# A change to a kernel

A Trainium2 kernel in Tile for eight cores. Each change is traced through the code before it is run; then its result is given, and at the end why.

## The inputs

From the reference program:

~~~python
D_MODEL = 1024
BATCH = 1
SEQ = 512
DEPTH = 2
N_EVEN = (DEPTH + 1) // 2
N_ODD = DEPTH // 2
D_FF = 2816
POOL_WINDOWS = (2, 4, 8, 16)
POOL_GROUPS = len(POOL_WINDOWS)
POOL_DIM = D_MODEL // 2
POOL_GROUP_DIM = POOL_DIM // POOL_GROUPS
MLA_HEADS = 8
QK_NOPE_DIM = D_MODEL // 16
QK_ROPE_DIM = D_MODEL // 32
QK_HEAD_DIM = QK_NOPE_DIM + QK_ROPE_DIM
V_HEAD_DIM = D_MODEL // 16
Q_LORA_RANK = 3 * D_MODEL // 8
KV_LORA_RANK = D_MODEL // 4
ROPE_THETA = 10000.0
Q_BLOCK = 128
MIX_IN_EVEN = POOL_DIM + Q_LORA_RANK + KV_LORA_RANK + QK_ROPE_DIM
MIX_OUT_EVEN = POOL_DIM + MLA_HEADS * V_HEAD_DIM
CONV_DIM = D_MODEL
CONV_WIDTH = 3
NORM_EPS = 1e-6
kernel_name = "hybrid_pool_mla_shortconv_macaron"
_drawn_inputs = setup_float32
def setup_float32(seed: int = 0) -> dict:
    key = jax.random.key(0)
    ks = iter(jax.random.split(key, 32))
    def dense(shape, fan_in):
        return jax.random.normal(next(ks), shape, jnp.float32) * (fan_in ** -0.5)
    def gain(shape):
        return 1.0 + 0.05 * jax.random.normal(next(ks), shape, jnp.float32)
    return {
        "x": jax.random.normal(next(ks), (BATCH, SEQ, D_MODEL), jnp.float32),
        "ffn1_norm": gain((DEPTH, D_MODEL)),
        "ffn1_w_gate": dense((DEPTH, D_MODEL, D_FF), D_MODEL),
        "ffn1_w_up": dense((DEPTH, D_MODEL, D_FF), D_MODEL),
        "ffn1_w_down": dense((DEPTH, D_FF, D_MODEL), D_FF),
        "mix_norm": gain((DEPTH, D_MODEL)),
        "ffn2_norm": gain((DEPTH, D_MODEL)),
        "ffn2_w_gate": dense((DEPTH, D_MODEL, D_FF), D_MODEL),
        "ffn2_w_up": dense((DEPTH, D_MODEL, D_FF), D_MODEL),
        "ffn2_w_down": dense((DEPTH, D_FF, D_MODEL), D_FF),
        "a_w_in": dense((N_EVEN, D_MODEL, MIX_IN_EVEN), D_MODEL),
        "a_q_a_norm": gain((N_EVEN, Q_LORA_RANK)),
        "a_w_q_up": dense((N_EVEN, Q_LORA_RANK, MLA_HEADS * QK_HEAD_DIM), Q_LORA_RANK),
        "a_kv_a_norm": gain((N_EVEN, KV_LORA_RANK)),
        "a_w_kv_up": dense((N_EVEN, KV_LORA_RANK, MLA_HEADS * (QK_NOPE_DIM + V_HEAD_DIM)), KV_LORA_RANK),
        "a_q_head_norm": gain((N_EVEN, QK_HEAD_DIM)),
        "a_k_head_norm": gain((N_EVEN, QK_HEAD_DIM)),
        "a_w_pool": dense((N_EVEN, POOL_GROUPS, POOL_GROUP_DIM, POOL_GROUP_DIM), POOL_GROUP_DIM),
        "a_pool_scale": gain((N_EVEN, POOL_DIM)),
        "a_w_out": dense((N_EVEN, MIX_OUT_EVEN, D_MODEL), MIX_OUT_EVEN),
        "c_w_in": dense((N_ODD, D_MODEL, 3 * CONV_DIM), D_MODEL),
        "c_conv_w": dense((N_ODD, CONV_WIDTH, CONV_DIM), CONV_WIDTH),
        "c_w_out": dense((N_ODD, CONV_DIM, D_MODEL), CONV_DIM),
    }
def setup_float32(seed=0):
    import zlib
    import numpy as np
    out = dict(_drawn_inputs(seed))
    spreads = {}
    factors = {'a_q_a_norm': 8.0,
     'a_kv_a_norm': 5.918,
     'a_q_head_norm': 8.0,
     'a_k_head_norm': 8.0,
     'ffn2_norm': 7.751,
     'a_pool_scale': 7.855}
    for name, (base, spread) in spreads.items():
        noise = np.random.default_rng([zlib.crc32(name.encode()), seed]).standard_normal(out[name].shape)
        drawn = base * np.exp(spread * noise) if base else spread * noise
        out[name] = __import__('jax').numpy.asarray(drawn.astype(out[name].dtype))
    for name, factor in factors.items():
        out[name] = (out[name] * factor).astype(out[name].dtype)
    return out
def setup_inputs():
    return {k: jnp.asarray(v).astype(jnp.bfloat16) for k, v in setup_float32(0).items()}
~~~

## The kernel

This version passes the check below.

~~~python
import numpy as np
import ml_dtypes
import concourse.bass as bass
import concourse.tile as tile
from concourse import mybir
from concourse.expressions_rust import smin
BF = mybir.dt.bfloat16
HF = mybir.dt.float16
F32 = mybir.dt.float32
I32 = mybir.dt.int32
ALU = mybir.AluOpType
ACTF = mybir.ActivationFunctionType
AX = mybir.AxisListType
G8 = [list(range(8))]
ALL = ("core_a", "core_b", "hbm")
D = 1024
S = 512
NB = 4
T = S // NB
TO = T // 8
NT = T // 128
FFS = 352
EPS = 1e-6
LEAD = 4.0
FP = 384
U = T / 256.0
def input_shard_spec():
    col = (None, None, ALL)
    return {
        "ffn1_w_gate": col, "ffn1_w_up": col, "ffn1_w_down": (None, ALL, None),
        "ffn2_w_gate": col, "ffn2_w_up": col, "ffn2_w_down": (None, ALL, None),
        "a_w_q_up": col, "a_w_kv_up": col,
        "a_w_pool": (None, ("core_a", "core_b"), None, "hbm"),
        "a_pool_scale": (None, ALL),
        "c_conv_w": col,
        "c_w_out": (None, ALL, None),
    }
def _tables():
    bf = ml_dtypes.bfloat16
    pos = np.arange(S, dtype=np.float32)
    inv = (10000.0 ** (-np.arange(0, 32, 2, dtype=np.float32) / 32)).astype(np.float32)
    ang = pos[:, None] * inv[None, :]
    cos, sin = np.cos(ang).T, np.sin(ang).T
    rot = np.zeros((128, S // 128, 2, 32), np.float32)
    for t in range(S // 128):
        c, sn = cos.T[t * 128:(t + 1) * 128], sin.T[t * 128:(t + 1) * 128]
        rot[:, t, 0, 0:16], rot[:, t, 0, 16:32] = c, c
        rot[:, t, 1, 0:16], rot[:, t, 1, 16:32] = -sn, sn
    ident = np.eye(128, dtype=np.float32)
    q = np.arange(128)
    mask = np.where(q[None, :] <= q[:, None], 0.0, -1e30).astype(np.float32)
    band = np.zeros((4, 128, 3, 128), np.float32)
    for g, w in enumerate((2, 4, 8, 16)):
        for to in range(128):
            for ti in range(max(0, to - w + 1), to + 1):
                band[g, ti, 0, to] += 1.0 / min(to + 1, w)
                band[g, ti, 1, to] += 1.0 / w
            band[g, to, 0, to] -= 1.0
            band[g, to, 1, to] -= 1.0
            for ti in range(to - w + 1, 0):
                band[g, 128 + ti, 2, to] += 1.0 / w
    sel = np.zeros((128, 2, 32), np.float32)
    for i in range(32):
        sel[96 + i, 0, i] = 1.0
        sel[96 + i, 1, (i + 16) % 32] = 1.0
    cc = np.zeros((128, 8), np.float32)
    cc[:, 0] = 1.0 / 384
    cc[:, 1] = 1.0 / 256
    cb = np.concatenate([ident, mask, sel.reshape(128, 64), cc,
                         np.full((128, 128), 1.0 / D, np.float32)], axis=1)
    return (rot.reshape(128, -1), cb.astype(bf), ident,
            band.reshape(4 * 128, 384).astype(bf))
def kernel(tc, ins, outs):
    nc = tc.nc
    out = outs[0]
    V, A, PE, P, SP = nc.vector, nc.scalar, nc.tensor, nc.gpsimd, nc.sync
    t_rot, t_cb, t_id, t_band = _tables()
    d_rot = nc.inline_tensor(t_rot, name="t_rot")
    d_cb = nc.inline_tensor(t_cb, name="t_cb")
    d_id = nc.inline_tensor(t_id, name="t_id")
    d_band = nc.inline_tensor(t_band, name="t_band")
    from contextlib import ExitStack
    with ExitStack() as es:
        const = es.enter_context(tc.sbuf_pool(name="const", bufs=1))
        wp = es.enter_context(tc.sbuf_pool(name="wp", bufs=4))
        act = es.enter_context(tc.sbuf_pool(name="act", bufs=4))
        ex = es.enter_context(tc.sbuf_pool(name="ex", bufs=4))
        ps = es.enter_context(tc.psum_pool(name="ps", bufs=2))
        warm = const.tile([128, 1], F32, name="warm")
        V.memset(warm[:], 0.0)
        A.activation(out=warm[:], in_=warm[:], func=ACTF.Tanh)
        xt = []
        cb = const.tile([128, t_cb.shape[1]], BF, name="cb")
        def load_x(i):
            t = act.tile([128, D], BF, name="xtok", bufs=4)
            SP.dma_start(out=t[:], in_=ins["x"][0, i * 128:(i + 1) * 128, :])
            xt.append(t)
        W = {}
        paced = []
        def load(dst, src, after=None):
            if after is not None:
                V.tensor_copy(out=dst[tuple([slice(0, 1)] * len(dst.shape))], in_=after)
            SP.dma_start(out=dst, in_=src)
        def load_ffn(idx, pieces=2):
            l, f = divmod(idx, 2)
            n = "ffn%d" % (f + 1)
            st = 8 // pieces
            jobs = []
            for nm in ("gate", "up"):
                w = wp.tile([128, 8, FP], BF, name="w_" + nm)
                P.memset(w[:, :, FFS:], 0.0)
                src = ins[n + "_w_" + nm][l].rearrange("(k p) f -> p k f", p=128)
                for i in range(pieces):
                    jobs.append((w[:, i * st:(i + 1) * st, 0:FFS], src[:, i * st:(i + 1) * st, :]))
                W[idx, nm] = w
            w = wp.tile([128, 3, D], BF, name="w_down")
            src = ins[n + "_w_down"][l]
            jobs.append((w[:, 0:2, :], src[0:256, :].rearrange("(k p) f -> p k f", p=128)))
            jobs.append((w[0:96, 2, :], src[256:352, :]))
            W[idx, "down"] = w
            return jobs
        A.dma_start(out=cb[:], in_=d_cb[:, :])
        zz = const.tile([128, 512], BF, name="zz")
        V.memset(zz[:], 0.0)
        wz = ps.tile([128, 512], F32, name="g")
        for i in range(10):
            PE.matmul(wz[:], lhsT=zz[:, 0:128], rhs=zz[:], start=True, stop=True)
        load_x(0)
        load_x(1)
        gains_raw = const.tile([48, 128], BF, name="gains_raw")
        for j, nm in enumerate(("ffn1_norm", "mix_norm", "ffn2_norm")):
            A.dma_start(out=gains_raw[j * 16:(j + 1) * 16, :],
                        in_=ins[nm][:, :].rearrange("l (k p) -> (l k) p", p=128))
        for j in load_ffn(0):
            load(*j)
        load_x(2)
        load_x(3)
        pid = SP.partition_id()
        xo = const.tile([NB * TO, D], BF, name="xo")
        for b in range(NB):
            SP.dma_start(out=xo[b * TO:(b + 1) * TO, :], in_=ins["x"][0, bass.ds(pid * TO + b * T, TO), :])
        ident = cb[:, 0:128]
        identh = const.tile([128, 128], HF, name="identh")
        P.tensor_copy(out=identh[:], in_=ident)
        maskb = cb[:, 128:256]
        sel = cb[:, 256:320]
        ccol = cb[:, 320:328]
        onesm = cb[:, 328:456]
        g_ps = ps.tile([128, 48], BF, name="m")
        PE.transpose(g_ps[:], gains_raw[:], ident[0:48, 0:48])
        gains = const.tile([128, 3, 2, 8], F32, name="gains")
        V.tensor_copy(out=gains[:].rearrange("p a b c -> p (a b c)"), in_=g_ps[:])
        def gain(which, l):
            return gains[:, which, l, :]
        win = ins["a_w_in"][0].rearrange("(k p) f -> p k f", p=128)
        w_lat = const.tile([128, 8, 128], BF, name="w_lat")
        w_u = const.tile([128, 8, 128], BF, name="w_u")
        lat_off = smin(512 + pid * 128, 1184 - 128)
        SP.dma_start(out=w_lat[:], in_=win[:, :, bass.ds(lat_off, 128)])
        SP.dma_start(out=w_u[:], in_=win[:, :, bass.ds((pid // 2) * 128, 128)])
        w_q = const.tile([128, 3, 128], HF, name="w_q")
        wqr = const.tile([128, 3, 96], BF, name="wqr")
        SP.dma_start(out=wqr[:], in_=ins["a_w_q_up"][0].rearrange("(k p) f -> p k f", p=128))
        w_kv = const.tile([128, 2, 128], HF, name="w_kv")
        wkr = const.tile([128, 2, 128], BF, name="wkr")
        SP.dma_start(out=wkr[:], in_=ins["a_w_kv_up"][0].rearrange("(k p) f -> p k f", p=128))
        gl = const.tile([128, 5], BF, name="gl")
        SP.dma_start(out=gl[:, 0:3], in_=ins["a_q_a_norm"][0].rearrange("(k p) -> p k", p=128), allow_slow_non_contiguous=True)
        SP.dma_start(out=gl[:, 3:5], in_=ins["a_kv_a_norm"][0].rearrange("(k p) -> p k", p=128), allow_slow_non_contiguous=True)
        gh = const.tile([128, 2, 96], BF, name="gh")
        for j, nm in enumerate(("a_q_head_norm", "a_k_head_norm")):
            SP.dma_start(out=gh[:, j, :], in_=ins[nm][0:1, :].partition_broadcast(128).rearrange("p o d -> p (o d)"))
        psc = const.tile([64, 1], BF, name="psc")
        SP.dma_start(out=psc[:], in_=ins["a_pool_scale"][0].rearrange("(p o) -> p o", o=1), allow_slow_non_contiguous=True)
        rot = const.tile([128, S // 128, 2, 32], F32, name="rot")
        SP.dma_start(out=rot[:].rearrange("p a b c -> p (a b c)"), in_=d_rot[:, :])
        band = const.tile([128, 3, 128], BF, name="band")
        SP.dma_start(out=band[:], in_=d_band[bass.ds((pid // 2) * 128, 128), :].rearrange("p (a b) -> p a b", a=3))
        w_pool = const.tile([128, 64], BF, name="w_pool")
        SP.dma_start(out=w_pool[:], in_=ins["a_w_pool"][0, 0])
        w_out = const.tile([128, D], BF, name="w_out")
        SP.dma_start(out=w_out[0:64, :], in_=ins["a_w_out"][0, bass.ds(pid * 64, 64), :])
        SP.dma_start(out=w_out[64:128, :], in_=ins["a_w_out"][0, bass.ds(pid * 64 + 512, 64), :])
        glf = const.tile([128, 5], F32, name="glf")
        gqk = const.tile([128, 64], F32, name="gqk")
        gr = const.tile([128, 2, 2, 32], F32, name="gr")
        rt = const.tile([128, 2, S // 128, 2, 32], F32, name="rt")
        pscf = const.tile([64, 1], F32, name="pscf")
        xres = []
        utok = const.tile([128, 4, 64], HF, name="utok")
        kT = const.tile([96, S], HF, name="kT")
        vtok = const.tile([128, 4, 64], BF, name="vtok")
        cu = const.tile([128, S + 2], F32, name="cu")
        def prep():
            P.memset(cu[:, 0:2], 0.0)
            P.tensor_copy(out=glf[:], in_=gl[:])
            for k in range(3):
                P.tensor_scalar(out=w_q[:, k, 0:96], in0=wqr[:, k, :], scalar1=glf[:, k:k + 1], scalar2=None, op0=ALU.mult)
            P.tensor_copy(out=w_q[:, :, 96:112], in_=w_q[:, :, 80:96])
            P.tensor_copy(out=w_q[:, :, 112:128], in_=w_q[:, :, 64:80])
            for k in range(2):
                P.tensor_scalar(out=w_kv[:, k, :], in0=wkr[:, k, :], scalar1=glf[:, 3 + k:4 + k], scalar2=None, op0=ALU.mult)
            P.tensor_copy(out=pscf[:], in_=psc[:])
            c = float(96 ** -0.5)
            P.tensor_tensor(out=gqk[:], in0=gh[:, 0, 0:64], in1=gh[:, 1, 0:64], op=ALU.mult)
            P.tensor_scalar(out=gqk[:], in0=gqk[:], scalar1=c, scalar2=None, op0=ALU.mult)
            P.tensor_copy(out=gr[:, :, 0, :], in_=gh[:, :, 64:96])
            P.tensor_copy(out=gr[:, :, 1, 0:16], in_=gh[:, :, 80:96])
            P.tensor_copy(out=gr[:, :, 1, 16:32], in_=gh[:, :, 64:80])
            P.tensor_scalar(out=gr[:, 0], in0=gr[:, 0], scalar1=c, scalar2=None, op0=ALU.mult)
            for j in range(2):
                for t in range(S // 128):
                    P.tensor_tensor(out=rt[:, j, t], in0=rot[:, t], in1=gr[:, j], op=ALU.mult)
        CW = {}
        def load_conv():
            cin = ins["c_w_in"][0].rearrange("(k p) (j f) -> p k j f", p=128, j=3)
            cw = const.tile([128, 8, 3, 128], BF, name="cw")
            co = const.tile([128, D], BF, name="co")
            cvb = const.tile([128, 3], BF, name="cvb")
            SP.dma_start(out=cvb[:], in_=ins["c_conv_w"][0].rearrange("j p -> p j"), allow_slow_non_contiguous=True)
            cv = const.tile([128, 3], F32, name="cv")
            P.tensor_copy(out=cv[:], in_=cvb[:])
            CW.update(cw=cw, co=co, cv=cv)
            return [(cw[:, :, j, :], cin[:, :, j, bass.ds(pid * 128, 128)]) for j in range(3)] + [(co[:], ins["c_w_out"][0])]
        def rsqrt(dst, src, shape, tag):
            y = act.tile(shape, F32, name="rq_y" + tag)
            a = act.tile(shape, F32, name="rq_a" + tag)
            ix = tuple([slice(None)] * len(shape))
            V.tensor_scalar(out=y[ix].bitcast(I32), in0=src.bitcast(I32), scalar1=-0.5, scalar2=float(0x5F111077),
                            op0=ALU.mult, op1=ALU.add)
            V.tensor_tensor(out=a[ix], in0=y[ix], in1=y[ix], op=ALU.mult)
            V.tensor_tensor(out=a[ix], in0=a[ix], in1=src, op=ALU.mult)
            V.scalar_tensor_tensor(out=a[ix], in0=a[ix], scalar=-2.2533052, in1=a[ix], op0=ALU.add, op1=ALU.mult)
            V.scalar_tensor_tensor(out=dst, in0=a[ix], scalar=2.28251879, in1=y[ix], op0=ALU.add, op1=ALU.mult)
        def a2a(b, y):
            r = ex.tile([128, 8, 8 * TO], HF, name="recv")
            with tc.collective(replica_groups=G8, shared_outs=[r[:]], sems=1, stream="s%d" % b) as cc:
                inc = cc.remote_dma_broadcast_einops(r[:], y[:].rearrange("p s c t -> p s (c t)"),
                                                     remote_sem=cc.sems[0], rearrange="R P S F -> S P R F")
                cc.wait_inc(cc.sems[0], inc, acquire=[r[:]])
            return r
        def ag(b, src, shape, name, bufs=4):
            r = ex.tile(shape, BF if name == "fin" else HF, name=name, bufs=bufs)
            with tc.collective(replica_groups=G8, shared_outs=[r[:]], sems=1, stream="s%d" % b) as cc:
                inc = cc.remote_dma_broadcast_einops(r[:], src, remote_sem=cc.sems[0], repeat="R P F -> S P R F")
                cc.wait_inc(cc.sems[0], inc, acquire=[r[:]])
            return r
        def project(b, ktiles):
            y = ex.tile([128, 8, 8, TO], HF, name="ysend")
            for cp in range(2):
                yp = ps.tile([128, 4, T], F32, name="y")
                for j in range(4):
                    c = 4 * cp + j
                    for i, (w, rhs) in enumerate(ktiles):
                        PE.matmul(yp[:, j, :], lhsT=w(c), rhs=rhs, start=i == 0, stop=i == len(ktiles) - 1)
                o = y[:, :, 4 * cp:4 * cp + 4, :].rearrange("p s c t -> p c s t")
                i_ = yp[:].rearrange("p c (s t) -> p c s t", t=TO)
                A.activation(out=o, in_=i_, func=ACTF.Copy)
                if cp == 0:
                    yield 4 * len(ktiles) * 0.134 * U, 0.0, False
            r = a2a(b, y)
            yield 4 * len(ktiles) * 0.134 * U, 3.5, True
            return r
        def reduce_norm(b, recv, scale, g, norm=True):
            sp = ps.tile([128, 8 * TO], F32, name="m")
            for s in range(8):
                PE.matmul(sp[:], lhsT=ident, rhs=recv[:, s, :], start=s == 0, stop=s == 7)
            x = xres[b]
            xf = x[:].rearrange("p c t -> p (c t)")
            V.scalar_tensor_tensor(out=xf, in0=sp[:], scalar=scale, in1=xf, op0=ALU.mult, op1=ALU.add)
            for _ in range(2):
                if paced:
                    load(*paced.pop(0), after=xf[0:1, 0:1])
            if not norm:
                yield 1.1 * U, 0.8, True
                return None
            sq = act.tile([128, 8, TO], BF, name="sq")
            A.activation(out=sq[:].rearrange("p c t -> p (c t)"), in_=xf, func=ACTF.Square)
            xg = act.tile([128, 8, TO], F32, name="xg")
            V.tensor_tensor(out=xg[:], in0=x[:], in1=g.unsqueeze(2).to_broadcast([128, 8, TO]), op=ALU.mult)
            yield 1.1 * U, 1.2, True
            mp = ps.tile([128, TO], F32, name="m")
            for c in range(8):
                PE.matmul(mp[:], lhsT=onesm, rhs=sq[:, c, :], start=c == 0, stop=c == 7)
            ms = act.tile([128, TO], F32, name="ms")
            V.tensor_scalar(out=ms[:], in0=mp[:], scalar1=EPS, scalar2=None, op0=ALU.add)
            rs = act.tile([128, TO], F32, name="rs")
            rsqrt(rs[:], ms[:], [128, TO], "n")
            hn = act.tile([128, 8, TO], HF, name="hn")
            V.tensor_tensor(out=hn[:], in0=xg[:], in1=rs[:].unsqueeze(1).to_broadcast([128, 8, TO]), op=ALU.mult)
            r = ag(b, hn[:].rearrange("p c t -> p (c t)"), [128, 8, 8 * TO], "hnall")
            yield 0.25, 4.5, False
            v = r[:].rearrange("p s (k t) -> p s k t", t=TO)
            return lambda k, lo=0, n=8: v[:, lo:lo + n, k, :]
        def ffn(b, idx, hn):
            h = act.tile([128, 3, T], BF, name="h")
            wg, wu, wd = W[idx, "gate"], W[idx, "up"], W[idx, "down"]
            gp = ps.tile([128, 3, T], F32, name="g")
            up = ps.tile([128, 3, T], F32, name="u")
            for w, p in ((wg, gp), (wu, up)):
                for t in range(3):
                    for k in range(8):
                        PE.matmul(p[:, t, :], lhsT=w[:, k, t * 128:(t + 1) * 128], rhs=hn(k), start=k == 0, stop=k == 7)
                    if t < 2 or p is gp:
                        yield 1.07 * U, 0.0, False
            th = act.tile([128, 3, T], F32, name="th", bufs=2)
            A.activation(out=th[:], in_=gp[:], func=ACTF.Tanh, scale=0.5)
            V.scalar_tensor_tensor(out=th[:], in0=th[:], scalar=1.0, in1=gp[:], op0=ALU.add, op1=ALU.mult)
            V.tensor_tensor(out=h[:], in0=th[:], in1=up[:], op=ALU.mult)
            yield 1.07 * U, 1.5, False
            kt = [(lambda c, t=t, M=M: wd[:M, t, c * 128:(c + 1) * 128], h[:M, t, :]) for t, M in enumerate((128, 128, 96))]
            return (yield from project(b, kt))
        def mixer_a(b, hn):
            lp = ps.tile([128, T], F32, name="g")
            for k in range(8):
                PE.matmul(lp[:], lhsT=w_lat[:, k, :], rhs=hn(k), start=k == 0, stop=k == 7)
            ls = act.tile([128, T], HF, name="ls")
            A.activation(out=ls[:], in_=lp[:], func=ACTF.Copy)
            L = ag(b, ls[:], [128, 8, T], "lat")
            yield 1.07 * U, 0.0, False
            up = ps.tile([128, T], F32, name="u")
            for k in range(8):
                PE.matmul(up[:], lhsT=w_u[:, k, :], rhs=hn(k), start=k == 0, stop=k == 7)
            ut = act.tile([128, T], HF, name="ut")
            V.tensor_copy(out=ut[:], in_=up[:])
            yield 1.07 * U, 0.6, False
            wp_ = ps.tile([128, NT, 64], F32, name="y")
            for tt in range(NT):
                PE.matmul(wp_[:, tt, :], lhsT=ut[:, tt * 128:(tt + 1) * 128], rhs=w_pool[:], start=True, stop=True)
            V.tensor_copy(out=utok[:, b * NT:(b + 1) * NT, :], in_=wp_[:])
            yield 0.1, 0.6, False
            po = ps.tile([64, T], F32, name="u")
            for tt in range(NT):
                gi = b * NT + tt
                o = po[:, tt * 128:(tt + 1) * 128]
                PE.matmul(o, lhsT=utok[:, gi, :], rhs=band[:, 0 if gi == 0 else 1, :], start=True, stop=gi == 0)
                if gi:
                    PE.matmul(o, lhsT=utok[:, gi - 1, :], rhs=band[:, 2, :], start=False, stop=True)
            cat = act.tile([128, T], BF, name="cat")
            V.tensor_scalar(out=cat[0:64, :], in0=po[:], scalar1=pscf[:], scalar2=None, op0=ALU.mult)
            yield 0.15, 2.0, False
            sqL = act.tile([128, 5, T], BF, name="sqL", bufs=2)
            A.activation(out=sqL[:], in_=L[:, 0:5, :], func=ACTF.Square)
            qT = act.tile([96, T], HF, name="qT")
            fq = []
            for tt in range(NT):
                ts = slice(tt * 128, (tt + 1) * 128)
                gi = b * NT + tt
                kp = ps.tile([128, 192], F32, name="y")
                for j in range(2):
                    PE.matmul(kp[:, 0:128], lhsT=L[:, 3 + j, ts], rhs=w_kv[:, j, :], start=j == 0, stop=j == 1)
                PE.matmul(kp[:, 128:192], lhsT=L[:, 5, ts], rhs=sel, start=True, stop=True)
                qp = ps.tile([128, 128], F32, name="u")
                for k in range(3):
                    PE.matmul(qp[:], lhsT=L[:, k, ts], rhs=w_q[:, k, :], start=k == 0, stop=k == 2)
                acc = act.tile([128, 3], F32, name="acc")
                jk = act.tile([128, 96], BF, name="jk")
                c = float(96 ** -0.5)
                A.activation(out=jk[:, 0:64], in_=kp[:, 0:64], func=ACTF.Square, scale=c, accum_out=acc[:, 0:1])
                A.activation(out=jk[:, 64:96], in_=kp[:, 128:160], func=ACTF.Square, scale=c, accum_out=acc[:, 1:2])
                jq = act.tile([128, 96], BF, name="jq")
                A.activation(out=jq[:], in_=qp[:, 0:96], func=ACTF.Square, scale=c, accum_out=acc[:, 2:3])
                qt = act.tile([128, 96], HF, name="qt")
                q2 = act.tile([128, 2, 32], F32, name="q2")
                V.tensor_tensor(out=q2[:], in0=qp[:, 64:128].rearrange("p (a c) -> p a c", a=2), in1=rt[:, 0, gi], op=ALU.mult)
                V.tensor_tensor(out=qt[:, 0:64], in0=qp[:, 0:64], in1=gqk[:], op=ALU.mult)
                V.tensor_tensor(out=qt[:, 64:96], in0=q2[:, 0, :], in1=q2[:, 1, :], op=ALU.add)
                yield 0.55, 0.8, True
                sp = ps.tile([128, 2], F32, name="m")
                for k in range(3):
                    PE.matmul(sp[:, 0:1], lhsT=sqL[:, k, ts], rhs=ccol[:, 0:1], start=k == 0, stop=k == 2)
                for j in range(2):
                    PE.matmul(sp[:, 1:2], lhsT=sqL[:, 3 + j, ts], rhs=ccol[:, 1:2], start=j == 0, stop=j == 1)
                X = act.tile([128, 3], F32, name="X")
                F = act.tile([128, 4], F32, name="F")
                e = act.tile([128, 2], F32, name="e")
                V.tensor_scalar(out=e[:], in0=sp[:], scalar1=EPS, scalar2=None, op0=ALU.add)
                V.scalar_tensor_tensor(out=X[:, 1:2], in0=acc[:, 1:2], scalar=EPS, in1=e[:, 1:2], op0=ALU.add, op1=ALU.mult)
                V.scalar_tensor_tensor(out=X[:, 0:1], in0=e[:, 0:1], scalar=EPS, in1=acc[:, 2:3], op0=ALU.mult, op1=ALU.add)
                V.tensor_tensor(out=X[:, 1:2], in0=X[:, 1:2], in1=acc[:, 0:1], op=ALU.add)
                V.tensor_copy(out=X[:, 2:3], in_=e[:, 1:2])
                rsqrt(F[:, 0:3], X[:], [128, 3], "c")
                V.scalar_tensor_tensor(out=F[:, 3:4], in0=F[:, 1:2], scalar=F[:, 2:3], in1=X[:, 2:3], op0=ALU.mult, op1=ALU.mult)
                kt = act.tile([128, 96], HF, name="kt")
                k2 = act.tile([128, 2, 32], F32, name="k2")
                V.scalar_tensor_tensor(out=k2[:], in0=kp[:, 128:192].rearrange("p (a c) -> p a c", a=2), scalar=F[:, 3:4],
                                       in1=rt[:, 1, gi], op0=ALU.mult, op1=ALU.mult)
                V.tensor_tensor(out=kt[:, 64:96], in0=k2[:, 0, :], in1=k2[:, 1, :], op=ALU.add)
                A.activation(out=kt[:, 0:64], in_=kp[:, 0:64], func=ACTF.Copy, scale=F[:, 1:2])
                A.activation(out=vtok[:, gi, :], in_=kp[:, 64:128], func=ACTF.Copy, scale=F[:, 2:3])
                fq.append(F)
                yield 0.2, 3.2, True
                tq = ps.tile([96, 2, 128], HF, name="m")
                PE.transpose(tq[:, 0, :], qt[:], identh[:])
                PE.transpose(tq[:, 1, :], kt[:], identh[:])
                V.tensor_copy(out=qT[:, ts], in_=tq[:, 0, :])
                V.tensor_copy(out=kT[:, gi * 128:(gi + 1) * 128], in_=tq[:, 1, :])
                yield 0.15, 0.6, True
            ap_ = ps.tile([128, T], F32, name="m")
            pts = []
            for tt in range(NT):
                gi = b * NT + tt
                n = gi + 1
                sc = ps.tile([128, n * 128], F32, name="g")
                qs = qT[:, tt * 128:(tt + 1) * 128]
                PE.matmul(sc[:], lhsT=qs, rhs=kT[:, 0:n * 128], start=True, stop=False)
                PE.matmul(sc[:, gi * 128:], lhsT=ident, rhs=maskb, start=False, stop=True)
                nm = act.tile([128, 4], F32, name="nm")
                V.reduce_max(out=nm[:, 0:1], in_=sc[:], axis=AX.X)
                V.scalar_tensor_tensor(out=nm[:, 1:2], in0=nm[:, 0:1], scalar=-1.0, in1=fq[tt][:, 0:1], op0=ALU.mult, op1=ALU.mult)
                pe = act.tile([128, n * 128], BF, name="pe", bufs=3)
                A.activation(out=pe[:], in_=sc[:], func=ACTF.Exp, bias=nm[:, 1:2], scale=fq[tt][:, 0:1], accum_out=nm[:, 2:3])
                V.reciprocal(nm[:, 3:4], nm[:, 2:3])
                dg = act.tile([128, 128], BF, name="dg", bufs=3)
                V.tensor_scalar(out=dg[:], in0=ident, scalar1=nm[:, 3:4], scalar2=None, op0=ALU.mult)
                pts.append((pe, dg, n))
                yield 0.15 * n, 0.0 if tt < NT - 1 else 1.8, True
            for tt in range(NT):
                pe, dg, n = pts[tt]
                pt = ps.tile([128, n, 128], F32, name="u")
                for j in range(n):
                    PE.matmul(pt[:, j, :], lhsT=pe[:, j * 128:(j + 1) * 128], rhs=dg[:], start=True, stop=True)
                pb = act.tile([128, n, 128], BF, name="pb", bufs=2)
                if tt % 2:
                    V.tensor_copy(out=pb[:], in_=pt[:])
                else:
                    A.activation(out=pb[:], in_=pt[:], func=ACTF.Copy)
                pts[tt] = (pb, n)
            yield 0.4, 0.6, True
            for tt in range(NT):
                pb, n = pts[tt]
                for j in range(n):
                    PE.matmul(ap_[64:128, tt * 128:(tt + 1) * 128], lhsT=vtok[:, j, :], rhs=pb[:, j, :],
                              start=j == 0, stop=j == n - 1)
            A.activation(out=cat[64:128, :], in_=ap_[64:128, :], func=ACTF.Copy)
            yield 0.4, 0.5, True
            return (yield from project(b, [(lambda c: w_out[:, c * 128:(c + 1) * 128], cat[:])]))
        def mixer_c(b, hn):
            if b == 0:
                pass
            cw, co, cv = CW["cw"], CW["co"], CW["cv"]
            pt = []
            for j, tag in ((1, "g"), (2, "u"), (0, "g")):
                p = ps.tile([128, T], F32, name=tag)
                for k in range(8):
                    PE.matmul(p[:], lhsT=cw[:, k, j, :], rhs=hn(k), start=k == 0, stop=k == 7)
                pt.append(p)
                yield 1.07 * U, 0.0 if j else 1.5, False
            gcs = act.tile([128, T], F32, name="gcs")
            A.activation(out=gcs[:], in_=pt[0][:], func=ACTF.Copy)
            o = 2 + b * T
            V.tensor_tensor(out=cu[:, o:o + T], in0=gcs[:], in1=pt[1][:], op=ALU.mult)
            yc = act.tile([128, T], F32, name="yc")
            V.tensor_scalar(out=yc[:], in0=cu[:, o - 2:o - 2 + T], scalar1=cv[:, 0:1], scalar2=None, op0=ALU.mult)
            V.scalar_tensor_tensor(out=yc[:], in0=cu[:, o - 1:o - 1 + T], scalar=cv[:, 1:2], in1=yc[:], op0=ALU.mult, op1=ALU.add)
            V.scalar_tensor_tensor(out=yc[:], in0=cu[:, o:o + T], scalar=cv[:, 2:3], in1=yc[:], op0=ALU.mult, op1=ALU.add)
            zc = act.tile([128, T], BF, name="zc")
            V.tensor_tensor(out=zc[:], in0=yc[:], in1=pt[2][:], op=ALU.mult)
            return (yield from project(b, [(lambda c: co[:, c * 128:(c + 1) * 128], zc[:])]))
        def start(b):
            hn0 = act.tile([128, 8, T], HF, name="hn0", bufs=2)
            for tt in range(NT):
                x = xt[b * NT + tt]
                junk = act.tile([128, D], BF, name="junk", bufs=1)
                ss = act.tile([128, 2], F32, name="ss")
                if tt % 2 == 0:
                    A.activation(out=junk[:], in_=x[:], func=ACTF.Square, accum_out=ss[:, 0:1])
                else:
                    V.tensor_tensor_reduce(out=junk[:], in0=x[:], in1=x[:], op0=ALU.mult, op1=ALU.add,
                                           scale=1.0, scalar=0.0, accum_out=ss[:, 0:1])
                V.tensor_scalar(out=ss[:, 0:1], in0=ss[:, 0:1], scalar1=1.0 / D, scalar2=EPS, op0=ALU.mult, op1=ALU.add)
                rsqrt(ss[:, 1:2], ss[:, 0:1], [128, 1], "s")
                dx = act.tile([128, 128], HF, name="dx")
                V.tensor_scalar(out=dx[:], in0=ident, scalar1=ss[:, 1:2], scalar2=None, op0=ALU.mult)
                for h2, tag in ((0, "u"), (1, "y")):
                    tp = ps.tile([128, 4, 128], F32, name=tag)
                    for k in range(4):
                        kk = h2 * 4 + k
                        PE.matmul(tp[:, k, :], lhsT=x[:, kk * 128:(kk + 1) * 128], rhs=dx[:], start=True, stop=True)
                    o = hn0[:, h2 * 4:h2 * 4 + 4, tt * 128:(tt + 1) * 128]
                    if h2 == 0:
                        V.tensor_tensor(out=o, in0=tp[:], in1=gain(0, 0)[:, 0:4].unsqueeze(2).to_broadcast([128, 4, 128]), op=ALU.mult)
                    else:
                        for k in range(4):
                            A.activation(out=o[:, k, :], in_=tp[:, k, :], func=ACTF.Copy, scale=gain(0, 0)[:, 4 + k:5 + k])
            yield 1.0, 0.0, False
            return lambda k: hn0[:, k, :]
        def residual():
            op = ps.tile([128, 8, NB * TO], BF, name="m")
            for k in range(8):
                PE.transpose(op[:, k, :], xo[:, k * 128:(k + 1) * 128], ident[0:NB * TO, 0:NB * TO])
            for b in range(NB):
                xr = const.tile([128, 8, TO], F32, name="xres%d" % b)
                V.tensor_copy(out=xr[:], in_=op[:, :, b * TO:(b + 1) * TO])
                xres.append(xr)
        def finish(b):
            TP = max(TO, 32)
            xb = act.tile([128, 8, TP], BF, name="xb")
            if TP > TO:
                V.memset(xb[:], 0.0)
            V.tensor_copy(out=xb[:, :, 0:TO], in_=xres[b][:])
            q = 128 // TP
            w = 8 // q
            tp = ps.tile([128, w, 128], BF, name="m")
            for k in range(8):
                PE.transpose(tp[k // w * TP:k // w * TP + TP, k % w, :], xb[:, k, :], ident, tile_position=(0, k // w * TP))
            xs = act.tile([128, w * 128], BF, name="xs")
            V.tensor_copy(out=xs[:], in_=tp[:].rearrange("p c t -> p (c t)"))
            r = ag(b, xs[:], [128, 8, w * 128], "fin", 2)
            o = out[0, b * T:(b + 1) * T, :].rearrange("(s p) d -> p s d", s=8)
            for j in range(q):
                (SP if j % 2 else A).dma_start(out=o[:, :, j * w * 128:(j + 1) * w * 128], in_=r[j * TP:j * TP + TO, :, :])
            yield 0.5, 2.0, True
        def block(b):
            hn = yield from start(b)
            if b == 0:
                prep()
                paced.extend(load_ffn(1) + load_ffn(2) + load_conv() + load_ffn(3))
            rc = yield from ffn(b, 0, hn)
            if b == 0:
                residual()
            hn = yield from reduce_norm(b, rc, 0.25, gain(1, 0))
            rc = yield from mixer_a(b, hn)
            hn = yield from reduce_norm(b, rc, 1.0, gain(2, 0))
            rc = yield from ffn(b, 1, hn)
            hn = yield from reduce_norm(b, rc, 0.25, gain(0, 1))
            rc = yield from ffn(b, 2, hn)
            hn = yield from reduce_norm(b, rc, 0.25, gain(1, 1))
            rc = yield from mixer_c(b, hn)
            hn = yield from reduce_norm(b, rc, 1.0, gain(2, 1))
            rc = yield from ffn(b, 3, hn)
            yield from reduce_norm(b, rc, 0.25, None, norm=False)
            yield from finish(b)
        with tc.manual_schedule(engines={mybir.EngineType.PE}):
            now = 0.0
            live = [[0.0, False, b, block(b), 0.0] for b in range(NB)]
            while live:
                ready = [e for e in live if e[0] <= now + 1e-9]
                if not ready:
                    now = min(e[0] for e in live)
                    continue
                e = min(ready, key=lambda e: (not e[1], e[4] + LEAD * e[2]))
                try:
                    cost, lat, urgent = next(e[3])
                    now += cost
                    e[0], e[1] = now + lat, urgent
                    e[4] += cost
                except StopIteration:
                    live.remove(e)
~~~

## The check

Each version is built for the chip and then run in the instruction-level simulator with its race detector on. The run must end, and the outputs must be finite and agree with the reference within bounds. A version can fail by a data race, a semaphore race, a deadlock, NaN or inf, wrong values, a read of memory that it has not written, or a refusal by the build. The simulator fills memory that was never written with NaN and refuses most reads of bytes that still belong to an earlier tile. Tile gives a tile its slot at its first write; tiles of one tag take their slots in the order in which the code first writes them, while other ready work may be reordered; a deadlock over slots is found when the kernel is built.

## Change 1, to the kernel above

~~~diff
--- before.py
+++ after.py
@@ -21,9 +21,11 @@
 NT = T // 128
 FFS = 352
 EPS = 1e-6
-LEAD = 4.0
+LEAD = 1.0
+XC = 0.73
+BG, EV, URG, SPLIT, JOIN = 1, 2, 3, 4, 5
 FP = 384
-U = T / 256.0
+MM = 0.067
 def input_shard_spec():
     col = (None, None, ALL)
     return {
@@ -257,9 +259,10 @@
                 i_ = yp[:].rearrange("p c (s t) -> p c s t", t=TO)
                 A.activation(out=o, in_=i_, func=ACTF.Copy)
                 if cp == 0:
-                    yield 4 * len(ktiles) * 0.134 * U, 0.0, False
+                    yield 4 * len(ktiles) * MM, [("A", .48)], BG
+            yield 4 * len(ktiles) * MM, [("A", .48)], EV
             r = a2a(b, y)
-            yield 4 * len(ktiles) * 0.134 * U, 3.5, True
+            yield 0.0, [("X", XC)], URG
             return r
         def reduce_norm(b, recv, scale, g, norm=True):
             sp = ps.tile([128, 8 * TO], F32, name="m")
@@ -268,17 +271,18 @@
             x = xres[b]
             xf = x[:].rearrange("p c t -> p (c t)")
             V.scalar_tensor_tensor(out=xf, in0=sp[:], scalar=scale, in1=xf, op0=ALU.mult, op1=ALU.add)
+            nl = min(2, len(paced))
             for _ in range(2):
                 if paced:
                     load(*paced.pop(0), after=xf[0:1, 0:1])
             if not norm:
-                yield 1.1 * U, 0.8, True
+                yield 8 * MM, [("V", .2)], URG
                 return None
             sq = act.tile([128, 8, TO], BF, name="sq")
             A.activation(out=sq[:].rearrange("p c t -> p (c t)"), in_=xf, func=ACTF.Square)
             xg = act.tile([128, 8, TO], F32, name="xg")
             V.tensor_tensor(out=xg[:], in0=x[:], in1=g.unsqueeze(2).to_broadcast([128, 8, TO]), op=ALU.mult)
-            yield 1.1 * U, 1.2, True
+            yield 8 * MM, [("V", .2), ("A", .2), ("V", .2)] + [("W", 1.1)] * nl, URG
             mp = ps.tile([128, TO], F32, name="m")
             for c in range(8):
                 PE.matmul(mp[:], lhsT=onesm, rhs=sq[:, c, :], start=c == 0, stop=c == 7)
@@ -288,8 +292,9 @@
             rsqrt(rs[:], ms[:], [128, TO], "n")
             hn = act.tile([128, 8, TO], HF, name="hn")
             V.tensor_tensor(out=hn[:], in0=xg[:], in1=rs[:].unsqueeze(1).to_broadcast([128, 8, TO]), op=ALU.mult)
+            yield 0.15, [("V", .085)] * 6 + [("V", .2)], EV
             r = ag(b, hn[:].rearrange("p c t -> p (c t)"), [128, 8, 8 * TO], "hnall")
-            yield 0.25, 4.5, False
+            yield 0.0, [("X", XC)], 0
             v = r[:].rearrange("p s (k t) -> p s k t", t=TO)
             return lambda k, lo=0, n=8: v[:, lo:lo + n, k, :]
         def ffn(b, idx, hn):
@@ -301,13 +306,15 @@
                 for t in range(3):
                     for k in range(8):
                         PE.matmul(p[:, t, :], lhsT=w[:, k, t * 128:(t + 1) * 128], rhs=hn(k), start=k == 0, stop=k == 7)
-                    if t < 2 or p is gp:
-                        yield 1.07 * U, 0.0, False
-            th = act.tile([128, 3, T], F32, name="th", bufs=2)
-            A.activation(out=th[:], in_=gp[:], func=ACTF.Tanh, scale=0.5)
-            V.scalar_tensor_tensor(out=th[:], in0=th[:], scalar=1.0, in1=gp[:], op0=ALU.add, op1=ALU.mult)
+                    if p is up and t == 0:
+                        th = act.tile([128, 3, T], F32, name="th", bufs=2)
+                        A.activation(out=th[:], in_=gp[:], func=ACTF.Tanh, scale=0.5)
+                        V.scalar_tensor_tensor(out=th[:], in0=th[:], scalar=1.0, in1=gp[:], op0=ALU.add, op1=ALU.mult)
+                        yield 8 * MM, [("A", .4), ("V", .47)], BG
+                    elif p is gp or t < 2:
+                        yield 8 * MM, [], BG
             V.tensor_tensor(out=h[:], in0=th[:], in1=up[:], op=ALU.mult)
-            yield 1.07 * U, 1.5, False
+            yield 8 * MM, [("V", .47)], 0
             kt = [(lambda c, t=t, M=M: wd[:M, t, c * 128:(c + 1) * 128], h[:M, t, :]) for t, M in enumerate((128, 128, 96))]
             return (yield from project(b, kt))
         def mixer_a(b, hn):
@@ -316,19 +323,20 @@
                 PE.matmul(lp[:], lhsT=w_lat[:, k, :], rhs=hn(k), start=k == 0, stop=k == 7)
             ls = act.tile([128, T], HF, name="ls")
             A.activation(out=ls[:], in_=lp[:], func=ACTF.Copy)
+            yield 8 * MM, [("A", .16)], EV
             L = ag(b, ls[:], [128, 8, T], "lat")
-            yield 1.07 * U, 0.0, False
+            yield 0.0, [("X", XC)], SPLIT
             up = ps.tile([128, T], F32, name="u")
             for k in range(8):
                 PE.matmul(up[:], lhsT=w_u[:, k, :], rhs=hn(k), start=k == 0, stop=k == 7)
             ut = act.tile([128, T], HF, name="ut")
-            V.tensor_copy(out=ut[:], in_=up[:])
-            yield 1.07 * U, 0.6, False
+            A.activation(out=ut[:], in_=up[:], func=ACTF.Copy)
+            yield 8 * MM, [("A", .16)], 0
             wp_ = ps.tile([128, NT, 64], F32, name="y")
             for tt in range(NT):
                 PE.matmul(wp_[:, tt, :], lhsT=ut[:, tt * 128:(tt + 1) * 128], rhs=w_pool[:], start=True, stop=True)
-            V.tensor_copy(out=utok[:, b * NT:(b + 1) * NT, :], in_=wp_[:])
-            yield 0.1, 0.6, False
+            A.activation(out=utok[:, b * NT:(b + 1) * NT, :], in_=wp_[:], func=ACTF.Copy)
+            yield 0.04, [("A", .15)], 0
             po = ps.tile([64, T], F32, name="u")
             for tt in range(NT):
                 gi = b * NT + tt
@@ -338,7 +346,7 @@
                     PE.matmul(o, lhsT=utok[:, gi - 1, :], rhs=band[:, 2, :], start=False, stop=True)
             cat = act.tile([128, T], BF, name="cat")
             V.tensor_scalar(out=cat[0:64, :], in0=po[:], scalar1=pscf[:], scalar2=None, op0=ALU.mult)
-            yield 0.15, 2.0, False
+            yield 0.15, [("V", .15)], JOIN
             sqL = act.tile([128, 5, T], BF, name="sqL", bufs=2)
             A.activation(out=sqL[:], in_=L[:, 0:5, :], func=ACTF.Square)
             qT = act.tile([96, T], HF, name="qT")
@@ -365,7 +373,7 @@
                 V.tensor_tensor(out=q2[:], in0=qp[:, 64:128].rearrange("p (a c) -> p a c", a=2), in1=rt[:, 0, gi], op=ALU.mult)
                 V.tensor_tensor(out=qt[:, 0:64], in0=qp[:, 0:64], in1=gqk[:], op=ALU.mult)
                 V.tensor_tensor(out=qt[:, 64:96], in0=q2[:, 0, :], in1=q2[:, 1, :], op=ALU.add)
-                yield 0.55, 0.8, True
+                yield 0.65, [("A", .5), ("A", .15), ("A", .15), ("A", .15)], URG
                 sp = ps.tile([128, 2], F32, name="m")
                 for k in range(3):
                     PE.matmul(sp[:, 0:1], lhsT=sqL[:, k, ts], rhs=ccol[:, 0:1], start=k == 0, stop=k == 2)
@@ -389,13 +397,13 @@
                 A.activation(out=kt[:, 0:64], in_=kp[:, 0:64], func=ACTF.Copy, scale=F[:, 1:2])
                 A.activation(out=vtok[:, gi, :], in_=kp[:, 64:128], func=ACTF.Copy, scale=F[:, 2:3])
                 fq.append(F)
-                yield 0.2, 3.2, True
+                yield 0.1, [("V", .07)] * 9 + [("V", .13), ("V", .13), ("A", .15)], URG
                 tq = ps.tile([96, 2, 128], HF, name="m")
                 PE.transpose(tq[:, 0, :], qt[:], identh[:])
                 PE.transpose(tq[:, 1, :], kt[:], identh[:])
                 V.tensor_copy(out=qT[:, ts], in_=tq[:, 0, :])
                 V.tensor_copy(out=kT[:, gi * 128:(gi + 1) * 128], in_=tq[:, 1, :])
-                yield 0.15, 0.6, True
+                yield 0.15, [("V", .15), ("V", .15)], URG
             ap_ = ps.tile([128, T], F32, name="m")
             pts = []
             for tt in range(NT):
@@ -414,7 +422,7 @@
                 dg = act.tile([128, 128], BF, name="dg", bufs=3)
                 V.tensor_scalar(out=dg[:], in0=ident, scalar1=nm[:, 3:4], scalar2=None, op0=ALU.mult)
                 pts.append((pe, dg, n))
-                yield 0.15 * n, 0.0 if tt < NT - 1 else 1.8, True
+                yield 0.07 * n + .07, [("V", .07 + .13 * n), ("V", .07), ("A", .25 + .08 * n), ("V", .07), ("V", .16)], URG
             for tt in range(NT):
                 pe, dg, n = pts[tt]
                 pt = ps.tile([128, n, 128], F32, name="u")
@@ -426,14 +434,14 @@
                 else:
                     A.activation(out=pb[:], in_=pt[:], func=ACTF.Copy)
                 pts[tt] = (pb, n)
-            yield 0.4, 0.6, True
+            yield 0.08 * gi + .08, [("A", .1 + .09 * n)], URG
             for tt in range(NT):
                 pb, n = pts[tt]
                 for j in range(n):
                     PE.matmul(ap_[64:128, tt * 128:(tt + 1) * 128], lhsT=vtok[:, j, :], rhs=pb[:, j, :],
                               start=j == 0, stop=j == n - 1)
             A.activation(out=cat[64:128, :], in_=ap_[64:128, :], func=ACTF.Copy)
-            yield 0.4, 0.5, True
+            yield 0.07 * n, [("A", .16)], URG
             return (yield from project(b, [(lambda c: w_out[:, c * 128:(c + 1) * 128], cat[:])]))
         def mixer_c(b, hn):
             if b == 0:
@@ -445,7 +453,7 @@
                 for k in range(8):
                     PE.matmul(p[:], lhsT=cw[:, k, j, :], rhs=hn(k), start=k == 0, stop=k == 7)
                 pt.append(p)
-                yield 1.07 * U, 0.0 if j else 1.5, False
+                yield 8 * MM, [] if j else [("A", .16), ("V", .2), ("V", .2), ("V", .26), ("V", .26), ("V", .2)], BG if j else 0
             gcs = act.tile([128, T], F32, name="gcs")
             A.activation(out=gcs[:], in_=pt[0][:], func=ACTF.Copy)
             o = 2 + b * T
@@ -483,7 +491,7 @@
                     else:
                         for k in range(4):
                             A.activation(out=o[:, k, :], in_=tp[:, k, :], func=ACTF.Copy, scale=gain(0, 0)[:, 4 + k:5 + k])
-            yield 1.0, 0.0, False
+            yield .5, [("V", .6), ("A", .5)], 0
             return lambda k: hn0[:, k, :]
         def residual():
             op = ps.tile([128, 8, NB * TO], BF, name="m")
@@ -510,7 +518,7 @@
             o = out[0, b * T:(b + 1) * T, :].rearrange("(s p) d -> p s d", s=8)
             for j in range(q):
                 (SP if j % 2 else A).dma_start(out=o[:, :, j * w * 128:(j + 1) * w * 128], in_=r[j * TP:j * TP + TO, :, :])
-            yield 0.5, 2.0, True
+            yield 0.0, [], 0
         def block(b):
             hn = yield from start(b)
             if b == 0:
@@ -532,18 +540,53 @@
             yield from reduce_norm(b, rc, 0.25, None, norm=False)
             yield from finish(b)
         with tc.manual_schedule(engines={mybir.EngineType.PE}):
+            free = {"A": 0.0, "V": 0.0, "X": 0.0}
+            def ops(t, todo):
+                for eng, d in todo:
+                    if eng == "W":
+                        free["X"] = max(free["X"], t + 1.5) + d
+                    elif eng == "X":
+                        t = max(free["X"], t + 0.5) + d
+                        free["X"] = t
+                        t += 0.35
+                    else:
+                        t = max(t, free[eng]) + d
+                        free[eng] = t
+                        t += 0.13
+                return t
+            class Run:
+                pass
+            live = []
             now = 0.0
-            live = [[0.0, False, b, block(b), 0.0] for b in range(NB)]
+            for b in range(NB):
+                e = Run()
+                e.b, e.gen, e.t, e.bg, e.kind, e.done, e.split = b, block(b), 0.0, 0.0, 0, 0.0, 0.0
+                live.append(e)
             while live:
-                ready = [e for e in live if e[0] <= now + 1e-9]
+                ready = [e for e in live if e.t <= now + 1e-9]
                 if not ready:
-                    now = min(e[0] for e in live)
+                    now = min(e.t for e in live)
                     continue
-                e = min(ready, key=lambda e: (not e[1], e[4] + LEAD * e[2]))
+                e = min(ready, key=lambda e: (e.kind != EV, e.t if e.kind == EV else 0.0, e.kind != URG, e.done + LEAD * e.b))
                 try:
-                    cost, lat, urgent = next(e[3])
-                    now += cost
-                    e[0], e[1] = now + lat, urgent
-                    e[4] += cost
+                    cost, todo, kind = next(e.gen)
                 except StopIteration:
                     live.remove(e)
+                    continue
+                t0 = e.t if e.kind == EV else now
+                now += cost
+                e.done += cost
+                end = ops(t0 if cost == 0 else now, todo)
+                if kind == BG:
+                    e.bg = max(e.bg, end)
+                    e.t = now
+                elif kind == SPLIT:
+                    e.split = end
+                    e.t = now
+                else:
+                    e.t = max(end, e.bg)
+                    if kind == JOIN:
+                        e.t = max(e.t, e.split)
+                        kind = URG
+                e.kind = kind
+            print("MODEL", now)
~~~

### Trace

1. The hunks in order.
 - Constants: `LEAD` goes from 4.0 to 1.0; `XC`, the kind codes and `MM` are added; `U` is removed.
 - `project`: costs change, and an EV yield now stands before `a2a`. The touched tiles are `ysend`, PSUM tag "y" and `recv`.
 - `reduce_norm`: `nl` is counted, the yields change, and an EV yield stands before `ag`.
 - `ffn`: the Tanh and first V operation are emitted after `up` t == 0. The tags are "g", "u" and `th`.
 - `mixer_a`: an EV yield precedes the `lat` gather; SPLIT and JOIN are added; the copies to `ut` and `utok` move from V to A; yields change.
 - `mixer_c`, `start`, `finish`: yields only.
 - Driver: new engine model and selection key, which decide the order in which blocks are emitted. PE stays under `manual_schedule`.

2. Names. Is `U` still read anywhere? Every yield that used `U` is rewritten in the hunks (`project`, `reduce_norm`, `ffn`, `mixer_a`, `mixer_c`), so no reader is left. `nl` is set before `paced` is popped, and it is used only in the yield. In `mixer_a`, `gi` and `n` in later yields come from loops that ran with NT = 1. `print` has no effect on the chip.

3. Moved copies. `A.activation(out=ut[:], in_=up[:], func=ACTF.Copy)` reads fp32 PSUM and writes fp16 SBUF; `utok` likewise. The Trainium skill's PSUM page lists ScalarE as a reader of PSUM, and the output is SBUF, so the narrow-write rule for PSUM is not touched. This is legal.

4. `ffn` move. Is `th` built before all of `gp` is written? The `gp` loop over t = 0..2 ends before `p is up` begins, so at `up` t == 0 all 24 `gp` matmuls are already traced. `h` is still written after `up` t = 2. Data order holds.

5. The driver, first trips, with S = 512, NB = 4, T = 128, NT = 1. All four runs begin with t = 0, kind 0, done 0. The key reduces to `e.done + LEAD * e.b`, so it is 0, 1, 2, 3.
 - Trip 1 takes b = 0. `start` yields `.5, [("V", .6), ("A", .5)], 0`. `now` = 0.5; V ends at 1.1, t = 1.23; A ends at 1.73, t = 1.86. So run 0 has t = 1.86.
 - Trip 2: `ready` needs t <= 0.5, which leaves b = 1, 2, 3. b = 1 is taken; `now` = 1.0. V is free at 1.1, so t becomes 1.83, and A ends at 2.33: run 1 has t = 2.46.
 - Trip 3: run 0 (1.86) is not ready at 1.0. b = 2 is taken; `now` = 1.5.
 - Trip 4: run 0 is still not ready at 1.5. b = 3 is taken; `now` = 2.0.
 - Trip 5: run 0 is ready (1.86 <= 2.0) and the first of its `ffn` is emitted.
 So all four `start` blocks are traced before any `ffn` matmul. In the earlier driver `start` gave latency 0.0 and key 1.0 for b = 0 against 4.0 for b = 1, so b = 0 went on into its `ffn` and reached 1.0 + 6 × 0.535 = 4.21 before b = 1 began.

6. Does any tile of `start` lack slots for four batches at once? `hn0 = act.tile([128, 8, T], HF, name="hn0", bufs=2)` has two slots. The writers are V and A in `start`; the readers are the `gp` and `up` matmuls of `ffn(b, 0, hn)`. Slot 0 goes to b = 0, slot 1 to b = 1. b = 2's first write needs `hn0` of b = 0 freed, and the last reader of that is `up` t = 2, k = 7 of b = 0's `ffn`. A wait of V alone would not be fatal if PE could reach that matmul, so the PSUM tags decide.

7. PSUM tag "u", two slots (`ps` has `bufs=2`). First writes in PE order: tp(b0), tp(b1), tp(b2), tp(b3), then `up` of b = 0.
 - tp(b0) and tp(b1) are drained by `V.tensor_tensor(out=o, in0=tp[:], ...)` into their own `hn0`, which have slots. Both free.
 - tp(b2) takes the slot of tp(b0), and tp(b3) takes that of tp(b1). Neither is blocked on PE.
 - The only reader of tp(b2) writes `hn0` of b = 2, which has no slot until b = 0's `up` matmuls finish. tp(b3) likewise hangs on `hn0` of b = 1, or on the allocation order behind b = 2.
 - `gp` of b = 0 uses tag "g" and proceeds: the warm-up `wz` held one slot, and the other is free.
 - `up` of b = 0 needs a "u" slot, and both are held by tp(b2) and tp(b3).
 The cycle is: `up`(b0) waits for tp(b2) to be released; tp(b2) waits for the V write into `hn0`(b2); that write waits for `hn0`(b0) to be released; that release waits for `up`(b0).

8. Could reordering break the cycle? V and A may be reordered, but every link is a data or slot dependency, not queue order. PE follows the code under `manual_schedule`, so `up`(b0) cannot be moved ahead of tp(b2). Tag order also fixes "u" by first write. Nothing opens it. A same-shaped block stands on tag "y" with the `h2 == 1` tiles, drained by A into the same `hn0`.

9. Remaining places, briefly. The EV yields before `a2a` and `ag` let other batches be emitted in between, but `y`, `hn` and `ls` are complete before their sends, and each batch has its own stream name. `utok` and `kT` of earlier batches are read by later ones; the smaller lead puts that emission order at risk too, yet that is past the first failure.

10. Forecast. The cycle of steps 6 and 7 follows from fixed arithmetic in the driver and holds on every schedule. It comes at the first `ffn`, ahead of any value or race question, and it is a slot cycle, which the build should find. A deadlock is expected.

Verdict before the run: it deadlocks (chance of passing: 4 in 100).

### Result

The version deadlocked.

~~~text
concourse.bass_interp.DeadlockException: Deadlock detected!
Tile hn0_259 (needed by I-278, InstTensorTensor from kernel.py::490) is waiting for a slot of tag 'hn0' (without tag= or offset=, a tile's tag is its name) of pool 'act' (bufs=2); all of that tag's slots are held by hn0_201, hn0_230.
Tile u_364 (needed by I-408, InstMatmult from kernel.py::308) is waiting for a slot of tag 'u' (without tag= or offset=, a tile's tag is its name) of pool 'ps' (bufs=2); all of that tag's slots are held by u_273, u_302.
If the tiles on a line above must be live at the same time, raise bufs= for their tag or give some of them another tag.
Core 0, ins I-285, InstActivation from kernel.py::493 deadlocked waiting for instruction I-284, InstActivation from kernel.py::493 to start in instruction I-285
Core 0, ins I-286, InstActivation from kernel.py::493 deadlocked waiting for instruction I-285, InstActivation from kernel.py::493 to start in instruction I-286
Core 0, ins I-307, InstTensorTensor from kernel.py::490 deadlocked waiting for instruction I-278, InstTensorTensor from kernel.py::490 to start in instruction I-307
Core 0, ins I-313, InstActivation from kernel.py::493 deadlocked waiting for instruction I-278, InstTensorTensor from kernel.py::490 to start in instruction I-313
Core 0, ins I-314, InstActivation from kernel.py::493 deadlocked waiting for instruction I-278, InstTensorTensor from kernel.py::490 to start in instruction I-314
Core 0, ins I-314, InstActivation from kernel.py::493 deadlocked waiting for instruction I-31
~~~

## Trying a fix

Steps 5 to 7 found it. `hn0_259`, needed by I-278 at line 490, is b = 2's; `hn0_201` and `hn0_230` are the first two. `u_364`, needed by I-408 at line 308, is b = 0's `up`, shut out by `u_273` and `u_302`. The message is cut. Four slots for `hn0` mend it. The same slip likely stands in `ffn`, `mixer_a` and `mixer_c`: tiles held over a yield need more slots or a limit on holders where their release depends on the work that waits for a slot.

~~~diff
--- before.py
+++ after.py
@@ -24,5 +24,5 @@
 LEAD = 1.0
 XC = 0.73
-BG, EV, URG, SPLIT, JOIN = 1, 2, 3, 4, 5
+BG, EV, URG, SPLIT, JOIN, HOLD, PIN = 1, 2, 3, 4, 5, 6, 7
 FP = 384
 MM = 0.067
@@ -311,7 +311,7 @@
                         A.activation(out=th[:], in_=gp[:], func=ACTF.Tanh, scale=0.5)
                         V.scalar_tensor_tensor(out=th[:], in0=th[:], scalar=1.0, in1=gp[:], op0=ALU.add, op1=ALU.mult)
-                        yield 8 * MM, [("A", .4), ("V", .47)], BG
+                        yield 8 * MM, [("A", .4), ("V", .47)], HOLD
                     elif p is gp or t < 2:
-                        yield 8 * MM, [], BG
+                        yield 8 * MM, [], HOLD
             V.tensor_tensor(out=h[:], in0=th[:], in1=up[:], op=ALU.mult)
             yield 8 * MM, [("V", .47)], 0
@@ -374,5 +374,5 @@
                 V.tensor_tensor(out=qt[:, 0:64], in0=qp[:, 0:64], in1=gqk[:], op=ALU.mult)
                 V.tensor_tensor(out=qt[:, 64:96], in0=q2[:, 0, :], in1=q2[:, 1, :], op=ALU.add)
-                yield 0.65, [("A", .5), ("A", .15), ("A", .15), ("A", .15)], URG
+                yield 0.65, [("A", .5), ("A", .15), ("A", .15), ("A", .15)], PIN
                 sp = ps.tile([128, 2], F32, name="m")
                 for k in range(3):
@@ -454,5 +454,5 @@
                     PE.matmul(p[:], lhsT=cw[:, k, j, :], rhs=hn(k), start=k == 0, stop=k == 7)
                 pt.append(p)
-                yield 8 * MM, [] if j else [("A", .16), ("V", .2), ("V", .2), ("V", .26), ("V", .26), ("V", .2)], BG if j else 0
+                yield 8 * MM, [] if j else [("A", .16), ("V", .2), ("V", .2), ("V", .26), ("V", .26), ("V", .2)], HOLD if j else 0
             gcs = act.tile([128, T], F32, name="gcs")
             A.activation(out=gcs[:], in_=pt[0][:], func=ACTF.Copy)
@@ -467,5 +467,5 @@
             return (yield from project(b, [(lambda c: co[:, c * 128:(c + 1) * 128], zc[:])]))
         def start(b):
-            hn0 = act.tile([128, 8, T], HF, name="hn0", bufs=2)
+            hn0 = act.tile([128, 8, T], HF, name="hn0", bufs=4)
             for tt in range(NT):
                 x = xt[b * NT + tt]
@@ -562,11 +562,16 @@
                 e = Run()
                 e.b, e.gen, e.t, e.bg, e.kind, e.done, e.split = b, block(b), 0.0, 0.0, 0, 0.0, 0.0
+                e.n = 0
                 live.append(e)
+            def blocked(e):
+                if any(o.b == e.b - 1 and o.n <= e.n for o in live):
+                    return True
+                return e.kind == JOIN and any(o.kind == PIN for o in live)
             while live:
-                ready = [e for e in live if e.t <= now + 1e-9]
+                ready = [e for e in live if e.t <= now + 1e-9 and not blocked(e)]
                 if not ready:
-                    now = min(e.t for e in live)
+                    now = min(e.t for e in live if not blocked(e))
                     continue
-                e = min(ready, key=lambda e: (e.kind != EV, e.t if e.kind == EV else 0.0, e.kind != URG, e.done + LEAD * e.b))
+                e = min(ready, key=lambda e: (e.kind != EV, e.t if e.kind == EV else 0.0, e.kind not in (URG, JOIN, PIN), e.kind != HOLD, e.done + LEAD * e.b))
                 try:
                     cost, todo, kind = next(e.gen)
@@ -574,9 +579,10 @@
                     live.remove(e)
                     continue
+                e.n += 1
                 t0 = e.t if e.kind == EV else now
                 now += cost
                 e.done += cost
                 end = ops(t0 if cost == 0 else now, todo)
-                if kind == BG:
+                if kind in (BG, HOLD):
                     e.bg = max(e.bg, end)
                     e.t = now
@@ -588,5 +594,4 @@
                     if kind == JOIN:
                         e.t = max(e.t, e.split)
-                        kind = URG
                 e.kind = kind
             print("MODEL", now)
~~~

Four `hn0` slots let every `start` drain its "u" and "y" tiles, for 4 KiB more per partition. `HOLD` leaves one batch inside `ffn` or `mixer_c`, `PIN` leaves one `kp`, so each PSUM tag keeps a slot that drains. The step count keeps writers of `utok`, `kT` and `cu` before their readers, and the lowest live batch is never blocked. Left at risk are weights popped from `paced` too late, and `pb` with two slots. Chance of passing: 83 in 100.

The patched version passed the check.

The run confirms that the patched version has neither the slot cycle nor a later fault that the check finds; it was not run on a chip. Four `hn0` slots cure the reported cycle. `HOLD` gives up interleaving of other non-urgent batches inside `ffn` and `mixer_c`, and the step count gives up overtaking. No run tested `HOLD`, `PIN` or the step count alone, so their need is not proven. `pe` and `dg` (`bufs=3`) and `pb` (`bufs=2`) also stay live over a yield with four batches.

## Why change 1 failed

The deciding rule is that a tile waits for a slot of its tag, and that the slot is taken at its first write, in code order. It comes from the text of the check and the `bufs` values in the code. Before the change, the key with `LEAD = 4.0` and the zero latency of `start` kept batch 0 in front until its last `up` matmul was emitted, before batch 2, whose key was 8.0, could be chosen.

On a chip. The build stops while the instructions are being ordered, so no program exists and nothing reaches a chip.

The trace in hindsight. Steps 5 to 7 decided it: the driver's first five trips by hand, then the two slots of `hn0` against the two of "u". The last sentence of the argument in step 8, that a same-shaped block stands on tag "y", goes too far: the "y" tile of batch 2 waits for `hn0`, but `up` of batch 0 needs no "y" slot, so that tile hangs on the cycle and is no link of it, and the message names no tile that waits for a "y" slot. The failed run settles the cycle. It does not settle the doubt in step 9 about `utok` and `kT` under the smaller lead, since the build stopped earlier. The patched version keeps `LEAD = 1.0` and passed, but its step count imposes the batch order, so its run says nothing of the failing version's own order past that point.

To carry over. When a change to the emission driver's costs, latencies or selection key lets more batches start at once, run its first trips by hand and count the live tiles of each tag against `bufs`, together with the PSUM tiles whose drains wait on them. More tiles than slots is only a wait; it is a deadlock where all of the tag's slots are held and the release of each depends, through data, slots or the fixed order of PE, on the work that waits for a slot.
